# A change to a kernel

A Trainium2 kernel in raw Bass. Each change is traced through the code before it is run; then its result is given, and at the end why.

## The inputs

From the reference program:

~~~python
D_MODEL = 1024
BATCH = 1
SEQ = 512
DEPTH = 1
DEC_BATCH = 8
DEC_SEQ = 8
PAST_LEN = 4096
PAGE_SIZE = 128
HEAD_DIM = 64
N_HEADS_DIFF = 4
DIFF_V_DIM = 2 * HEAD_DIM
N_HEADS_DIL = 8
DIL_PAIRS = ((128, 1), (512, 4), (2048, 16))
WINDOW_MAX = 2048
Q_BLOCK = 128
D_FF = -(-8 * D_MODEL // (3 * 256)) * 256
ROPE_THETA = 10000.0
NORM_EPS = 1e-6
SUBLN_EPS = 1e-5
Q_A_COLS = N_HEADS_DIFF * 2 * HEAD_DIM
V_A_COLS = N_HEADS_DIFF * DIFF_V_DIM
QKV_B_COLS = N_HEADS_DIL * HEAD_DIM
QKV_COLS = 2 * Q_A_COLS + V_A_COLS + 3 * QKV_B_COLS
MIX_WIDTH = V_A_COLS + QKV_B_COLS
SPLIT_POINTS = (Q_A_COLS, 2 * Q_A_COLS, 2 * Q_A_COLS + V_A_COLS,
                2 * Q_A_COLS + V_A_COLS + QKV_B_COLS, 2 * Q_A_COLS + V_A_COLS + 2 * QKV_B_COLS)
SCALE = HEAD_DIM ** -0.5
kernel_name = "hymba_diff_dilated_decode_step"
_drawn_inputs = setup_inputs
def setup_inputs(seed: int = 0) -> dict:
    key = jax.random.key(seed)
    ks = jax.random.split(key, 24)
    f32 = jnp.float32
    n_pages = PAST_LEN // PAGE_SIZE
    n_pool = (5 * DEC_BATCH * n_pages + 3) // 4
    w_buf = min(WINDOW_MAX, PAST_LEN)
    def nrm(k, shape, scale=1.0):
        return scale * jax.random.normal(k, shape, f32)
    page_table = jax.random.permutation(ks[4], n_pool)[:DEC_BATCH * n_pages].reshape(DEC_BATCH, n_pages).astype(jnp.int32)
    return {
        "x_prompt": nrm(ks[0], (BATCH, SEQ, D_MODEL)),
        "x_sample": nrm(ks[1], (DEC_BATCH, DEC_SEQ, D_MODEL)),
        "cache_k_diff": nrm(ks[2], (DEPTH, n_pool, PAGE_SIZE, N_HEADS_DIFF, 2 * HEAD_DIM)),
        "cache_v_diff": nrm(ks[3], (DEPTH, n_pool, PAGE_SIZE, N_HEADS_DIFF, DIFF_V_DIM)),
        "page_table": page_table,
        "state_k_win": nrm(ks[5], (DEPTH, DEC_BATCH, w_buf, N_HEADS_DIL, HEAD_DIM)),
        "state_v_win": nrm(ks[6], (DEPTH, DEC_BATCH, w_buf, N_HEADS_DIL, HEAD_DIM)),
        "norm_attn_g": 1.0 + nrm(ks[7], (DEPTH, D_MODEL), 0.01),
        "w_in": nrm(ks[8], (DEPTH, D_MODEL, QKV_COLS), D_MODEL ** -0.5),
        "lambda_q1": nrm(ks[9], (DEPTH, HEAD_DIM), 0.1),
        "lambda_k1": nrm(ks[10], (DEPTH, HEAD_DIM), 0.1),
        "lambda_q2": nrm(ks[11], (DEPTH, HEAD_DIM), 0.1),
        "lambda_k2": nrm(ks[12], (DEPTH, HEAD_DIM), 0.1),
        "subln_g": 1.0 + nrm(ks[13], (DEPTH, DIFF_V_DIM), 0.01),
        "w_out": nrm(ks[14], (DEPTH, MIX_WIDTH, D_MODEL), MIX_WIDTH ** -0.5),
        "norm_ffn_g": 1.0 + nrm(ks[15], (DEPTH, D_MODEL), 0.01),
        "w_gate": nrm(ks[16], (DEPTH, D_MODEL, D_FF), D_MODEL ** -0.5),
        "w_up": nrm(ks[17], (DEPTH, D_MODEL, D_FF), D_MODEL ** -0.5),
        "w_down": nrm(ks[18], (DEPTH, D_FF, D_MODEL), D_FF ** -0.5),
        "norm_final_g": 1.0 + nrm(ks[19], (D_MODEL,), 0.01),
    }
def setup_inputs(seed=0):
    import zlib
    import numpy as np
    out = dict(_drawn_inputs(seed))
    spreads = {}
    factors = {'norm_attn_g': 5.638,
     'lambda_q1': 6.487,
     'lambda_k1': 8.0,
     'subln_g': 38.311,
     'norm_ffn_g': 32.178,
     'norm_final_g': 31.997,
     'lambda_q2': 8.0,
     'lambda_k2': 8.0}
    for name, (base, spread) in spreads.items():
        noise = np.random.default_rng([zlib.crc32(name.encode()), seed]).standard_normal(out[name].shape)
        drawn = base * np.exp(spread * noise) if base else spread * noise
        out[name] = __import__('jax').numpy.asarray(drawn.astype(out[name].dtype))
    for name, factor in factors.items():
        out[name] = (out[name] * factor).astype(out[name].dtype)
    return out
~~~

## The kernel

This version passes the check below. Parts that the changes do not touch are left out, as marked.

~~~python
import math
import numpy as np
import concourse.bass as bass
from concourse import mybir
F32 = mybir.dt.float32
F32R = mybir.dt.float32r
I32 = mybir.dt.int32
ALU = mybir.AluOpType
ACT = mybir.ActivationFunctionType
AX = mybir.AxisListType
ds = bass.ds
P = 128
D = 1024
KT = D // P
SEQ, DB, DT = 512, 8, 8
NS = DB * DT
NT = SEQ + NS
HALF = NT // 2
NBLK = 5
ROWS = [P, P, P, P, NS]
PAST, PAGE, NPAGES, NPOOL = 4096, 128, 32, 320
WBUF, QKVB = 2048, 512
FF = 2816
FT = FF // P
SCALE = 64 ** -0.5
LAMBDA_INIT = 0.8 - 0.6 * math.exp(-0.3 * 0)
EPS, SUB_EPS = 1e-6, 1e-5
NEG = -1e30
CW = 1408
DOWN_K = FT // 2
DIL = ((128, 1), (512, 4), (2048, 16))
C_COS, C_SIN = 0, NT
C_WMASK = 2 * NT
C_DMASK = C_WMASK + SEQ
C_ID = C_DMASK + SEQ
C_LW = C_ID + P
WPAGES = 10
C_MINI = C_LW + WPAGES * P
C_SECOND = C_MINI + 2 * DT
C_END = C_SECOND + 1
def log_count(delta):
    delta = np.asarray(delta)
    n = sum(((delta >= 0) & (delta <= w) & (delta % d == 0)).astype(np.int64) for w, d in DIL)
    return np.where(n > 0, np.log(np.maximum(n, 1)) / SCALE, NEG).astype(np.float32)
# ... lines 45 to 88 left out
    def landed(self, slots, b, g):
        per_seq = sum(n for n, q in zip(self.dmas, slots) if q == slots[g])
        so_far = sum(n for n, q in zip(self.dmas[:g + 1], slots) if q == slots[g])
        return b * (16 * per_seq) + 16 * so_far
    def pt_slot(self, q):
        return q % 2
    def before(self, slots, b, g):
        same = [q for q in range(g) if slots[q] == slots[g]]
        if same:
            return b, same[-1]
        return b - 1, max(q for q in range(self.groups) if slots[q] == slots[g])
def build(nc, ins, outs):
    from contextlib import ExitStack
    ctx = ExitStack()
    with ctx:
        cursor = [(nc.sbuf_base + 63) // 64 * 64]
        def region(nbytes):
            at = cursor[0]
            cursor[0] += nbytes
            return at
        def at(name, shape, offset, dt=F32):
            return nc.alloc_sbuf_tensor_at(name, shape, dt, offset=offset)
# ... lines 111 to 122 left out
        h_lo = at("h_lo", [P, KT, NT], h0 + KT * NT * 4, F32R)
        a0 = region(2 * FT * NT * 4)
        a_hi = at("a_hi", [P, FT, NT], a0, F32R)
        a_lo = at("a_lo", [P, FT, NT], a0 + FT * NT * 4, F32R)
        f0 = region(4 * NT * 4)
        ffn_tmp = at("ffn_tmp", [P, 4, NT], f0)
# ... lines 129 to 193 left out
        def psum(name, banks):
            return ctx.enter_context(nc.psum_tensor(name, [P, banks, 512], F32))
        main_ps = psum("main_ps", 4)
        tr_ps = psum("tr_ps", 2)
        o_ps = psum("o_ps", 2)
        def sem(name):
            return ctx.enter_context(nc.semaphore(name))
# ... lines 201 to 204 left out
        w_hi_done, w_lo_done, w_used = sem("w_hi_done"), sem("w_lo_done"), sem("w_used")
# ... lines 206 to 228 left out
        e_copied, e_t, e_added = sem("e_copied"), sem("e_t"), sem("e_added")
        sig_done, gate_done, act_done, ahi_done, alo_done = (
            sem("sig_done"), sem("gate_done"), sem("act_done"), sem("ahi_done"), sem("alo_done"))
        y_scaled, y_out = sem("y_scaled"), sem("y_out")
        w_in = ins["w_in"].rearrange("l (k p) c -> p (l k) c", p=P)
# ... lines 234 to 245 left out
        C_OUT, C_GU, C_DOWN, C_ALL = 24, 32, 32 + 2 * FT, 32 + 2 * FT + 16
        N_CONST = 11
        N_STORE = 2 * (2 + 1 + DB)
        UNITS = KT * SEQ // P
        waits_met = sem("waits_met")
        def norm_bank(blk, q):
            return (tr_ps[:, q], main_ps[:, q], main_ps[:, 2 + q])[blk % 3]
        def settle(engine):
            engine.sem_inc(waits_met, 1)
        def load(sp, kd, b, g, keys, first, ids):
# ... lines 256 to 258 left out
            sb, q = kd.before(slots, b, g)
            if not kd.window and g % 2 == 0:
                ids[:] = nc.values_load_multi_w_load_instructions(
                    page_ids[0:1, ds(b * NPAGES + 4 * g, 8)], engines=[sp.engine], min_val=0, max_val=NPOOL - 1,
                    skip_runtime_bounds_check_because="page_table holds numbers of pages in the pool")[1]
            if not (first and g == slot):
                if keys:
                    sp.wait_ge(kd.kt_done, (sb * kd.groups + (q + 1)) * 4)
                else:
                    sp.wait_ge(kd.pv_items, sb * kd.items + (q + 1))
                settle(sp)
            if not kd.window:
                for k in range(4):
                    sp.dma_start(ring[:, slot, k, :], cache[ds(ids[4 * (g % 2) + k], 1)].squeeze(0)).then_inc(landed[slot], 16)
# ... lines 273 to 279 left out
        def load_mini(sp, kd, b, par, keys):
            buf, landed = (k_mini, kd.kmini_landed) if keys else (v_mini, kd.vmini_landed)
            if kd.window:
                src = (kw_s if keys else vw_s)[ds(b, 1), WBUF - DT:WBUF, :].squeeze(0)
            else:
                src = (kd_s if keys else vd_s)[ds(b, 1), :, :].squeeze(0)
            sp.dma_start(buf[0:DT, par, :], src).then_inc(landed[par], 16)
        def sequences(engine, step, between):
            def in_order(kd, first):
                for b in range(first, 2):
                    for g in range(kd.items):
                        step(kd, b, b, g)
                with engine.Fori(1, DB // 2) as i:
                    for j in range(2):
                        for g in range(kd.items):
                            step(kd, i * 2 + j, j, g)
# ... lines 296 to 307 left out
        def has_keys(b):
            return not isinstance(b, int) or b < DB
        def lagged(kd, b, par, g, lag):
            back, item = (1, g - lag) if g >= lag else (2, g - lag + kd.items)
            if isinstance(b, int) and not 0 <= b - back < DB:
                return None
            return b - back, (par + back) % 2, item
        block = ctx.enter_context(nc.Block())
        @block.sync
        def _(sp):
            consts = ins["consts"]
            def chunk(n, j, dst_cols, src, first=False):
                if not first:
                    sp.wait_ge(w_lo_done, n - 1)
                sp.dma_start(w_raw[:, j, 0:dst_cols[0] * P].rearrange("p (k c) -> p k c", c=P), src)\
                    .then_inc(w_landed[j], 16)
            PIECES = 4
            rows = (WBUF - DT) // PIECES
            def shift_window(name, b, q):
                src = ins["state_" + name].rearrange("l b r h d -> (l b) r (h d)")
                dst = outs[name + "_sample"].rearrange("l b r h d -> (l b) r (h d)")
                sp.dma_start(dst[ds(b, 1), q * rows:(q + 1) * rows, :], src[ds(b, 1), DT + q * rows:DT + (q + 1) * rows, :])\
                    .then_inc(copy_done, 16)
            LATE = 4
# ... lines 332 to 341 left out
            def w_in_chunk(n):
                kind, s, t = n // 8, n % 8 // 4, n % 4
                chunk(n, n % 2, (KT,), view[:, :, s, kind, t * P:(t + 1) * P], first=n < 2)
# ... lines 345 to 361 left out
            def store(dst, src):
                sp.dma_start(dst, src).then_inc(new_kv_out, 16)
            def store_new(tok, names, n_evac):
                sp.wait_ge(tok_evac, n_evac)
                for s, (prompt, sample) in enumerate(names):
                    c = slice(512 * s, 512 * s + 512)
                    store(outs[prompt].rearrange("l o (b p) h d -> p (l o b) (h d)", p=P), tok[:, 0:4, c])
                    if s == 0:
                        store(outs[sample].rearrange("l b t h d -> (l b t) (h d)"), tok[0:NS, 4, c])
                    else:
                        dst = outs[sample].rearrange("l b t h d -> (l b) t (h d)")
                        for b in range(DB):
                            store(dst[b, WBUF - DT:WBUF, :], tok[b * DT:(b + 1) * DT, 4, c])
# ... lines 375 to 416 left out
            def gate_up_chunks(t, shifts=None):
                for j, w in enumerate((w_gate, w_up)):
                    chunk(C_GU + t * 2 + j, j, (KT,), w[:, :, ds(t * P, P)])
                    if shifts:
                        shift_window("v_win", shifts[0], shifts[1] + j)
            with sp.Fori(0, LATE) as i:
                for half in range(2):
                    gate_up_chunks(i * 2 + half, (i + (DB - LATE), 2 * half))
            with sp.Fori(2 * LATE, FT) as t:
                gate_up_chunks(t)
            with sp.Fori(0, KT) as m:
                chunk(C_DOWN + m * 2, 0, (DOWN_K,), w_down[:, 0:DOWN_K, ds(m * P, P)])
                chunk(C_DOWN + m * 2 + 1, 1, (DOWN_K,), w_down[:, DOWN_K:FT, ds(m * P, P)])
            yp = outs["y_prompt"].rearrange("o (b p) d -> p (o b) d", p=P)
            ys = outs["y_sample"].rearrange("b t d -> (b t) d")
# ... lines 432 to 438 left out
        def _(pool):
            nc.gpsimd.memset(ones[:, :], 1.0).then_inc(ones_set, 1)
            def split(n, j, width):
                pool.wait_ge(w_hi_done, n + 1)
                nc.gpsimd.tensor_tensor(w_lo[:, j, 0:width], w_raw[:, j, 0:width],
                                        w_hi[:, j, 0:width].bitcast(F32), ALU.subtract).then_inc(w_lo_done, 1)
# ... lines 445 to 462 left out
            def fetch_q(kd, b, j, first):
                if not first:
                    pool.wait_ge(kd.scored, (b - 1) * kd.items)
                settle(pool)
                for c in range(2):
                    rows = slice(64 * c, 64 * c + 64)
                    nc.gpsimd.tensor_copy(q_bd[rows, j, :, DT * c:DT * c + DT],
                                          qT[rows, kd.tile0:kd.tile0 + 4, ds(b * DT + SEQ, DT)])\
                        .then_inc(kd.q_ready, 1)
                    pool.wait_ge(kd.q_ready, b * 2 + (c + 1))
                    settle(pool)
            def head_scale(g):
                r = sub_r[g // 2][:, g % 2, :]
                pool.wait_ge(sub_rstd, 2 * g + 2)
                nc.gpsimd.tensor_tensor(r, r, oT[:, g, 0:SEQ], ALU.mult).then_inc(sub_rstd2, 1)
                pool.wait_ge(sub_rstd2, g + 1)
                nc.gpsimd.tensor_scalar(oT[:, g, 0:SEQ], r, g_sub8, None, ALU.mult).then_inc(sub_norm, 1)
# ... lines 480 to 495 left out
            with pool.Fori(C_DOWN // 2, C_ALL // 2) as i:
                for j in range(2):
                    split(i * 2 + j, j, DOWN_K * P)
        @block.tensor
        def _(pe):
            def product(n, j, act_hi, act_lo, kts, bank, start=True, stop=True, k0=0, gated=None):
                pe.wait_ge(w_lo_done, n + 1)
                for k in range(kts):
                    w = slice(k * P, k * P + P)
                    if gated:
                        pe.wait_ge(gated, k + 1)
                    for wt, act, at_first in ((w_hi, act_hi, True), (w_hi, act_lo, False), (w_lo, act_hi, False)):
                        for c in range(2):
                            last = nc.tensor.matmul(
                                main_ps[:, 2 * bank + c, 0:HALF], wt[:, j, w],
                                act[:, k0 + k, c * HALF:(c + 1) * HALF],
                                start=start and k == 0 and at_first,
                                stop=stop and k == kts - 1 and wt is w_lo)
                last.then_inc(w_used, 1)
                return last
            def tok_transposes(src, m_done):
                for blk in range(NBLK):
                    r = ROWS[blk]
                    dst = tr_ps[0:r, 0, blk * P:(blk + 1) * P] if blk < 4 else tr_ps[0:r, 1, 0:P]
                    last = nc.tensor.transpose(dst, src[:, blk * P:blk * P + r], ident[:, :])
                last.then_inc(m_done, 1)
            def norm_transposes(u, blk):
                r = ROWS[blk]
                pe.wait_ge(xn_done, u + 1)
                if blk >= 3:
                    pe.wait_ge(hlo_done, 2 * (u - 2))
                for kt in range(KT):
                    last = nc.tensor.transpose(norm_bank(blk, kt // 4)[:, (kt % 4) * P:(kt % 4) * P + r],
                                               xn[0:r, u % 2, kt * P:(kt + 1) * P], ident[0:r, 0:r])
                last.then_inc(xn_t, 1)
# ... lines 531 to 534 left out
            def proj(n, j, first=False):
                if not first:
                    pe.wait_ge(tile_free, n - 1)
                product(n, j, h_hi, h_lo, KT, j)
# ... lines 539 to 543 left out
            def turn(m, j, ready, count, first=False):
                pe.wait_ge(ready, count)
                if not first:
                    pe.wait_ge(tok_evac, m)
                tok_transposes(feat[:, j, :], tok_t)
# ... lines 549 to 560 left out
            def proj_v(n, j):
                pe.wait_ge(v_copied, n - 17)
                product(n, j, h_hi, h_lo, KT, j)
# ... lines 564 to 573 left out
            def scores(u):
                T, qb = divmod(u, 4)
                n = (qb + 1) * P
                if u >= 2:
                    pe.wait_ge(masked, u - 1)
                for c in range(2):
                    r = slice(64 * c, 64 * c + 64)
                    last = nc.tensor.matmul(main_ps[:, 2 * (u % 2) + c, 0:n], qT[r, T, qb * P:(qb + 1) * P],
                                            kT[r, T, 0:n], start=True, stop=True)
                last.then_inc(scores_done, 1)
            def transpose_weights(u):
                T, qb = divmod(u, 4)
                pe.wait_ge(weights, u + 1)
                if u >= 1:
                    pe.wait_ge(probs_t_evac, u)
                if u == UNITS // 2:
                    pe.wait_ge(sub_ms, 3)
                for c in range(2 if T >= 4 else 1):
                    for kb in range(qb + 1):
                        last = nc.tensor.transpose(tr_ps[:, c, kb * P:(kb + 1) * P],
                                                   prob[:, u % 4, c, kb * P:(kb + 1) * P], ident[:, :])
                last.then_inc(probs_t, 1)
            def weigh(u):
                T, qb = divmod(u, 4)
                pe.wait_ge(probs_t_evac, u + 1)
                if qb == 0 and T >= 2:
                    pe.wait_ge(o_evac, T - 1)
                    if T < 6:
                        pe.wait_ge(sub_sq_done, T - 1)
                cols = slice(qb * P, (qb + 1) * P)
                for c in range(2 if T >= 4 else 1):
                    for kb in range(qb + 1):
                        if T >= 4:
                            r = slice(64 * c, 64 * c + 64)
                            dst, w = o_ps[r, T % 2, cols], v_tok[:, kb, T * P + 64 * c:T * P + 64 * c + 64]
                        else:
                            dst, w = o_ps[:, T % 2, cols], v_tok[:, kb, T * P:(T + 1) * P]
                        last = nc.tensor.matmul(dst, w, probT[:, u % 2, c, kb * P:(kb + 1) * P],
                                                start=kb == 0, stop=kb == qb)
                last.then_inc(pv_done, 1)
            def sum_squares(g):
                pe.wait_ge(sub_sq_done, g + 1)
                if g:
                    pe.wait_ge(sub_ms, g)
                dst = tr_ps[:, 1, :]
                if g == 3:
                    pe.wait_ge(masked, UNITS - 1)
                    dst = main_ps[:, 0, :]
                nc.tensor.matmul(dst, ones[:, :], sub_sq[:, g % 2, :], start=True, stop=True).then_inc(sub_sum, 1)
            pe.wait_ge(kt_saved, KT)
            pe.wait_ge(rope_done, 2 * KT)
            pe.wait_ge(tok_evac, 2 * KT)
            for step in range(UNITS + 3):
                if step < UNITS:
                    scores(step)
                if 0 <= step - 2 < UNITS:
                    transpose_weights(step - 2)
                if step >= 3:
                    weigh(step - 3)
                if step in (9, 13, 17):
                    sum_squares((step - 9) // 4)
            sum_squares(3)
            def transpose_keys(kd, b, g):
                pe.wait_ge(kd.k_landed[kd.k_slot[g]], kd.landed(kd.k_slot, b, g))
                if g == 0 and not (isinstance(b, int) and b == 0):
                    pe.wait_ge(kd.mini_t_evac, b)
                for f in range(4):
                    if not (isinstance(b, int) and b == 0 and g == 0):
                        pe.wait_ge(kd.kt_dve if f % 2 else kd.kt_act, (b * kd.groups + g) * 2 + (f // 2 - 1))
                    for k in range(kd.sizes[g]):
                        last = nc.tensor.transpose(main_ps[:, f, k * P:(k + 1) * P],
                                                   k_ring[:, kd.k_slot[g], k, f * P:(f + 1) * P], ident[:, :])
                    last.then_inc(kd.kt_done, 1)
            def scores_bank(kd, b, q):
                if q >= 2:
                    pe.wait_ge(kd.s_evac, b * kd.items + (q - 1))
                elif not (isinstance(b, int) and b == 0):
                    pe.wait_ge(kd.s_evac, b * kd.items)
            def score_keys(kd, b, g, par):
                base = (b * kd.groups + g) * 2
                pe.wait_ge(kd.kt_act, base + 2)
                pe.wait_ge(kd.kt_dve, base + 2)
                scores_bank(kd, b, g)
                n = kd.sizes[g] * P
                for f in range(4):
                    last = nc.tensor.matmul(tr_ps[32 * f:32 * f + 32, g % 2, 0:n], q_bd[:, par, f, :],
                                            kt_sb[:, g % 2, f, 0:n], start=True, stop=True)
                last.then_inc(kd.scored, 1)
            def transpose_new_keys(kd, b, par):
                pe.wait_ge(kd.kmini_landed[par], (b - par) * 8 + 16)
                pe.wait_ge(kd.kt_act, (b * kd.groups + kd.groups) * 2 - 1)
                settle(pe)
                for f in range(4):
                    last = nc.tensor.transpose(main_ps[:, 0, f * DT:(f + 1) * DT], k_mini[0:DT, par, f * P:(f + 1) * P],
                                               ident[0:DT, 0:DT])
                last.then_inc(kd.mini_t, 1)
            def score_new_keys(kd, b, par):
                pe.wait_ge(kd.mini_t_evac, b + 1)
                scores_bank(kd, b, kd.groups)
                settle(pe)
                for f in range(4):
                    last = nc.tensor.matmul(tr_ps[32 * f:32 * f + 32, kd.groups % 2, 0:DT], q_bd[:, par, f, :],
                                            km_t[:, f, :], start=True, stop=True)
                last.then_inc(kd.scored, 1)
            def transpose_probs(kd, b, par, q):
                if q == 0:
                    pe.wait_ge(kd.exp_done, b + 1)
                if not (isinstance(b, int) and b == 0 and q == 0):
                    pe.wait_ge(kd.pt_evac, b * kd.items + q)
                settle(pe)
                if q < kd.groups:
                    for k in range(kd.sizes[q]):
                        c = sum(kd.sizes[:q]) * P + k * P
                        last = nc.tensor.transpose(o_ps[:, 0, k * P:(k + 1) * P], s_sb[:, par, c:c + P], ident[:, :])
                else:
                    last = nc.tensor.transpose(o_ps[0:DT, 0, 0:P], s_sb[:, par, kd.pages * P:kd.keys], ident[:, :])
                last.then_inc(kd.pt_done, 1)
            def weigh_values(kd, b, par, q):
                pe.wait_ge(kd.pt_evac, b * kd.items + (q + 1))
                if q == 0 and not (isinstance(b, int) and b == 0):
                    pe.wait_ge(kd.o_copied, b)
                if q < kd.groups:
                    slot = kd.v_slot[q]
                    pe.wait_ge(kd.v_landed[slot], kd.landed(kd.v_slot, b, q))
                    for k in range(kd.sizes[q]):
                        for f in range(4):
                            last = nc.tensor.matmul(o_ps[32 * f:32 * f + 32, 1, 0:P],
                                                    pt_sb[:, kd.pt_slot(q), k, 32 * f:32 * f + 32],
                                                    v_ring[:, slot, k, f * P:(f + 1) * P], start=q == 0 and k == 0, stop=False)
                else:
                    pe.wait_ge(kd.vmini_landed[par], (b - par) * 8 + 16)
                    settle(pe)
                    for f in range(4):
                        last = nc.tensor.matmul(o_ps[32 * f:32 * f + 32, 1, 0:P],
                                                pt_sb[0:DT, kd.pt_slot(q), 0, 32 * f:32 * f + 32],
                                                v_mini[0:DT, par, f * P:(f + 1) * P], start=False, stop=True)
                last.then_inc(kd.pv_items, 1)
            def turn_output(kd, b):
                pe.wait_ge(kd.o_scaled, b + 1)
                nc.tensor.transpose(o_ps[:, 1, P:2 * P], o_row[:, :], ident[:, :]).then_inc(kd.o_t, 1)
            def step(kd, b, par, g):
                if kd is win and isinstance(b, int) and b == 0 and g == 0:
                    pe.wait_ge(diff.mini_t_evac, DB)
                    pe.wait_ge(diff.kt_dve, DB * diff.groups * 2)
                    pe.wait_ge(diff.s_evac, DB * diff.items)
                if has_keys(b) and g == 0:
                    pe.wait_ge(kd.q_ready, b * 2 + 2)
                    settle(pe)
                ended = lagged(kd, b, par, g, 4)
                if ended and ended[2] == kd.items - 1:
                    turn_output(kd, ended[0])
                if has_keys(b):
                    if g < kd.groups:
                        transpose_keys(kd, b, g)
                    else:
                        transpose_new_keys(kd, b, par)
                values = lagged(kd, b, par, g, 3)
                if values:
                    weigh_values(kd, *values)
                probs_of = lagged(kd, b, par, g, 2)
                if probs_of:
                    transpose_probs(kd, *probs_of)
                if has_keys(b):
                    if g < kd.groups:
                        score_keys(kd, b, g, par)
                    else:
                        score_new_keys(kd, b, par)
            pe.wait_ge(o_evac, KT)
            pe.wait_ge(sub_ms, 4)
            def sum_sample_squares():
                pe.wait_ge(diff.o_copied, DB)
                pe.wait_ge(sub_sq_done, 5)
                pe.wait_ge(win.s_evac, win.items)
                nc.tensor.matmul(tr_ps[:, 1, 0:4 * NS], ones[:, :], sub_sq_s[:, :, :].rearrange("p g t -> p (g t)"),
                                 start=True, stop=True).then_inc(sub_sum, 1)
            sequences(pe, step, sum_sample_squares)
            def turn_back(e, j, first=False):
                pe.wait_ge(e_copied, e + 1)
                if not first:
                    pe.wait_ge(e_added, e)
                tok_transposes(y_feat[:, j, :], e_t)
            def out_tile(m, j, first=False):
                if m >= 2:
                    pe.wait_ge(e_copied, m - 1)
                product(m + C_OUT, j, h_hi, h_lo, KT, j, gated=mix_lo if first else None)
            out_tile(0, 0, True)
            out_tile(1, 1)
            turn_back(0, 0, True)
            for m in range(2, KT):
                out_tile(m, m % 2)
                turn_back(m - 1, (m - 1) % 2)
            turn_back(KT - 1, 1)
            pe.wait_ge(e_added, KT)
            for blk in range(NBLK):
                norm_transposes(NBLK + blk, blk)
            pe.wait_ge(hlo_done, 4 * NBLK)
            def gate_up(t, first=False):
                if not first:
                    pe.wait_ge(gate_done, t)
                product(t * 2 + C_GU, 0, h_hi, h_lo, KT, 0)
                if not first:
                    pe.wait_ge(act_done, t)
                product(t * 2 + (C_GU + 1), 1, h_hi, h_lo, KT, 1)
            gate_up(0, True)
            with pe.Fori(1, FT) as t:
                gate_up(t)
            pe.wait_ge(alo_done, FT)
            def down_tile(m, j, first=False):
                if not first:
                    pe.wait_ge(e_copied, m + (KT - 1))
                product(m * 2 + C_DOWN, 0, a_hi, a_lo, DOWN_K, j, stop=False)
                product(m * 2 + (C_DOWN + 1), 1, a_hi, a_lo, DOWN_K, j, start=False, k0=DOWN_K)
            down_tile(0, 0, True)
            down_tile(1, 1, True)
            turn_back(KT, 0)
            with pe.Fori(0, 3) as i:
                down_tile(i * 2 + 2, 0)
                turn_back(i * 2 + (KT + 1), 1)
                down_tile(i * 2 + 3, 1)
                turn_back(i * 2 + (KT + 2), 0)
            turn_back(2 * KT - 1, 1)
        @block.scalar
        def _(act):
            def norm_stats(u, blk):
                r = ROWS[blk]
                nc.scalar.activation(sq_junk[0:r, u % 2, :], x[0:r, blk, :], ACT.Square,
                                     accum_out=ss[0:r, u:u + 1]).then_inc(sumsq_done, 1)
            def norm_root(u, blk):
                r = ROWS[blk]
                act.wait_ge(meansq_done, u + 1)
                nc.scalar.activation(rms[0:r, u:u + 1], ms[0:r, u:u + 1], ACT.Sqrt).then_inc(rms_done, 1)
            def norm_hi(u, blk):
                r = ROWS[blk]
                act.wait_ge(xn_t, u + 1)
                for q in range(2):
                    nc.scalar.activation(h_hi[:, 4 * q:4 * q + 4, blk * P:blk * P + r],
                                         norm_bank(blk, q).rearrange("p (k c) -> p k c", k=4)[:, :, 0:r], ACT.Copy)\
                        .then_inc(hhi_done, 1)
            def split_hi(n, j, half, width=D, first=False):
                act.wait_ge(w_landed[j], half * 16 + 16)
                if not first:
                    act.wait_ge(w_used, n - 1)
                    act.wait_ge(w_lo_done, n - 1)
                nc.scalar.activation(w_hi[:, j, 0:width], w_raw[:, j, 0:width], ACT.Copy).then_inc(w_hi_done, 1)
            for blk in range(NBLK):
                act.wait_ge(x_in[blk], 16)
                if blk >= 2:
                    act.wait_ge(sumsq_done, blk - 1)
                norm_stats(blk, blk)
                if blk:
                    norm_root(blk - 1, blk - 1)
            norm_root(NBLK - 1, NBLK - 1)
            split_hi(0, 0, 0, first=True)
            split_hi(1, 1, 0, first=True)
            for blk in range(NBLK):
                norm_hi(blk, blk)
            act.wait_ge(lam_step, 2)
            nc.scalar.activation(lam_exp, lam_sum, ACT.Exp).then_inc(lam_e, 1)
            def rotate_halves(n, j, first=False):
                act.wait_ge(w_used, n + 1)
                if not first:
                    act.wait_ge(rope_done, n - 1)
                for q in range(4):
                    s = slice(32 * q, 32 * q + 32)
                    d = slice(32 * (q ^ 1), 32 * (q ^ 1) + 32)
                    last = nc.scalar.activation(rot[d, j, :].rearrange("p (c n) -> p c n", c=2),
                                                main_ps[s, 2 * j:2 * j + 2, 0:HALF], ACT.Copy)
                last.then_inc(rot_done, 1)
            def evac_tok(m, dst, t):
                act.wait_ge(tok_t, m + 1)
                nc.scalar.activation(dst[:, 0:4, ds(t * P, P)], tr_ps[:, 0, :].rearrange("p (b c) -> p b c", b=4), ACT.Copy)
                nc.scalar.activation(dst[0:NS, 4:5, ds(t * P, P)], tr_ps[0:NS, 1:2, 0:P], ACT.Copy).then_inc(tok_evac, 1)
            for n in (0, 1):
                split_hi(n + 2, n, 1)
                rotate_halves(n, n, True)
            with act.Fori(1, 4) as i:
                for j in range(2):
                    split_hi(i * 2 + (2 + j), j, i + 1)
                    rotate_halves(i * 2 + j, j)
            split_hi(10, 0, 5)
            rotate_halves(8, 0)
            with act.Fori(0, 3) as i:
                split_hi(i * 2 + 11, 1, i + 5)
                rotate_halves(i * 2 + 9, 1)
                evac_tok(i * 2, k_tok, i * 2)
                split_hi(i * 2 + 12, 0, i + 6)
                rotate_halves(i * 2 + 10, 0)
                evac_tok(i * 2 + 1, k_tok, i * 2 + 1)
            split_hi(17, 1, 8)
            rotate_halves(15, 1)
            evac_tok(6, k_tok, 6)
            evac_tok(7, k_tok, 7)
            def copy_v(t, j):
                act.wait_ge(w_used, t + 17)
                act.wait_ge(tok_t, t + 7)
                nc.scalar.activation(feat[:, j, :].rearrange("p (c n) -> p c n", c=2), main_ps[:, 2 * j:2 * j + 2, 0:HALF],
                                     ACT.Copy).then_inc(v_copied, 1)
            act.wait_ge(kt_saved, KT)
            split_hi(18, 0, 9)
            copy_v(0, 0)
            with act.Fori(0, 2) as i:
                split_hi(i * 2 + 19, 1, i + 9)
                copy_v(i * 2 + 1, 1)
                evac_tok(i * 2 + 8, v_tok, i * 2)
                split_hi(i * 2 + 20, 0, i + 10)
                copy_v(i * 2 + 2, 0)
                evac_tok(i * 2 + 9, v_tok, i * 2 + 1)
            split_hi(23, 1, 11)
            for t in (5, 6, 7):
                copy_v(t, t % 2)
                evac_tok(7 + t, v_tok, t - 1)
            evac_tok(15, v_tok, 7)
            def expo(u):
                n = (u % 4 + 1) * P
                act.wait_ge(neg_max, u + 1)
                for c in range(2):
                    k = 2 * (u % 4) + c
                    last = nc.scalar.activation(prob[:, u % 4, c, 0:n], prob[:, u % 4, c, 0:n], ACT.Exp,
                                                bias=pneg[:, k:k + 1], scale=SCALE, accum_out=pden[:, k:k + 1])
                last.then_inc(probs, 1)
            def evac_probs(u):
                n = (u % 4 + 1) * P
                act.wait_ge(probs_t, u + 1)
                if u >= 2:
                    act.wait_ge(pv_done, u - 1)
                c = 2 if u // 4 >= 4 else 1
                nc.scalar.activation(probT[:, u % 2, 0:c, 0:n], tr_ps[:, 0:c, 0:n], ACT.Copy).then_inc(probs_t_evac, 1)
            def evac_out(T):
                act.wait_ge(pv_done, T * 4 + 4)
                nc.scalar.activation(oT[:, T, 0:SEQ], o_ps[:, T % 2, :], ACT.Copy).then_inc(o_evac, 1)
                if T < 4:
                    if T >= 2:
                        act.wait_ge(sub_sum, T - 1)
                    nc.scalar.activation(sub_sq[:, T % 2, :], o_ps[:, T % 2, :], ACT.Square).then_inc(sub_sq_done, 1)
            for step in range(UNITS + 3):
                if 0 <= step - 2 < UNITS:
                    evac_probs(step - 2)
                if step < UNITS:
                    expo(step)
                if step >= 3 and (step - 3) % 4 == 3:
                    evac_out((step - 3) // 4)
            act.wait_ge(sub_ms, 4)
            for r in sub_r:
                nc.scalar.activation(r[:, :, :], r[:, :, :], ACT.Sqrt).then_inc(sub_rms, 1)
            def evac_keys(kd, b, g):
                for f in (0, 2):
                    act.wait_ge(kd.kt_done, (b * kd.groups + g) * 4 + (f + 1))
                    if kd is win and isinstance(b, int) and b == 0:
                        act.wait_ge(diff.scored, DB * diff.items)
                    if f == 0:
                        if g >= 2:
                            act.wait_ge(kd.scored, b * kd.items + (g - 1))
                        elif not (isinstance(b, int) and b == 0):
                            act.wait_ge(kd.scored, b * kd.items)
                    n = kd.sizes[g] * P
                    nc.scalar.activation(kt_sb[:, g % 2, f, 0:n], main_ps[:, f, 0:n], ACT.Copy).then_inc(kd.kt_act, 1)
            def evac_new_keys(kd, b):
                act.wait_ge(kd.mini_t, b + 1)
                nc.scalar.activation(km_t[:, :, :], main_ps[:, 0, 0:4 * DT].rearrange("p (f t) -> p f t", t=DT), ACT.Copy)\
                    .then_inc(kd.mini_t_evac, 1)
            def evac_probs_t(kd, b, q):
                act.wait_ge(kd.pt_done, b * kd.items + (q + 1))
                if q >= 2:
                    act.wait_ge(kd.pv_items, b * kd.items + (q - 1))
                elif not (isinstance(b, int) and b == 0):
                    act.wait_ge(kd.pv_items, b * kd.items + (q - 1 if kd.items % 2 == 0 else 0))
                if q < kd.groups:
                    n = kd.sizes[q]
                    dst, src = pt_sb[:, kd.pt_slot(q), 0:n, :], o_ps[:, 0, 0:n * P].rearrange("p (k c) -> p k c", c=P)
                else:
                    dst, src = pt_sb[0:DT, kd.pt_slot(q), 0, :], o_ps[0:DT, 0, 0:P]
                nc.scalar.activation(dst, src, ACT.Copy).then_inc(kd.pt_evac, 1)
            def exps(kd, b, par):
                act.wait_ge(kd.bias_done, b + 1)
                nc.scalar.activation(s_sb[:, par, 0:kd.keys], s_sb[:, par, 0:kd.keys], ACT.Exp, scale=SCALE,
                                     bias=s_bias[:, par:par + 1], accum_out=s_den[:, par:par + 1]).then_inc(kd.exp_done, 1)
            def step(kd, b, par, g):
                if has_keys(b):
                    if g < kd.groups:
                        evac_keys(kd, b, g)
                    else:
                        evac_new_keys(kd, b)
                probs_of = lagged(kd, b, par, g, 2)
                if probs_of:
                    evac_probs_t(kd, probs_of[0], probs_of[2])
                before = lagged(kd, b, par, g, 0)
                if g == 0 and before:
                    exps(kd, before[0], before[1])
                if kd is win and isinstance(b, int) and b == DB and g < 2:
                    act.wait_ge(win.scored, DB * win.items)
                    split_hi(24 + g, g, 12)
            act.wait_ge(w_lo_done, 24)
            def root_sample_squares():
                act.wait_ge(diff.o_written, DB)
                nc.scalar.activation(sub_sq_s[:, :, :], oT[:, 0:4, SEQ:NT], ACT.Square).then_inc(sub_sq_done, 1)
                act.wait_ge(sub_ms, 5)
                nc.scalar.activation(sub_r_s[:, :], sub_r_s[:, :], ACT.Sqrt).then_inc(sub_rms, 1)
            sequences(act, step, root_sample_squares)
            act.wait_ge(win.o_written, DB)
            act.wait_ge(sub_norm, 5)
            for g in range(KT):
                nc.scalar.activation(h_hi[:, g, :], oT[:, g, :], ACT.Copy).then_inc(mix_hi, 1)
            def copy_e(e, j, chunks, first=False):
                act.wait_ge(w_used, chunks)
                if not first:
                    act.wait_ge(e_t, e - 1)
                nc.scalar.activation(y_feat[:, j, :].rearrange("p (c n) -> p c n", c=2), main_ps[:, 2 * j:2 * j + 2, 0:HALF],
                                     ACT.Copy).then_inc(e_copied, 1)
            for e in range(KT):
                split_hi(e + 26, e % 2, 13 + e // 2)
                copy_e(e, e % 2, C_OUT + e + 1, e < 2)
            act.wait_ge(e_added, KT)
# ... lines 986 to 994 left out
            def sigmoid(t, j, first=False):
                act.wait_ge(w_used, t * 2 + (C_GU + 1))
                if not first:
                    act.wait_ge(act_done, t - 1)
                nc.scalar.activation(ffn_tmp[:, j, :].rearrange("p (c n) -> p c n", c=2), main_ps[:, 0:2, 0:HALF],
                                     ACT.Sigmoid).then_inc(sig_done, 1)
            def act_high(t, j):
                act.wait_ge(act_done, t + 1)
                nc.scalar.activation(a_hi[:, ds(t, 1), :].squeeze(1), ffn_tmp[:, 2 + j, :], ACT.Copy).then_inc(ahi_done, 1)
            def gate_turn(t, j, first=False, width=D):
                split_hi(t * 2 + (C_GU + 2), 0, t + (C_GU // 2 + 1), width)
                sigmoid(t, j, first)
                split_hi(t * 2 + (C_GU + 3), 1, t + (C_GU // 2 + 1), width)
                act_high(t, j)
            gate_turn(0, 0, True)
            gate_turn(1, 1, True)
            with act.Fori(1, FT // 2 - 1) as i:
                for j in range(2):
                    gate_turn(i * 2 + j, j)
            gate_turn(FT - 2, 0)
            gate_turn(FT - 1, 1, width=DOWN_K * P)
            act.wait_ge(alo_done, FT)
            def down_turn(m, j, last=False):
                if not last:
                    for c in range(2):
                        split_hi(m * 2 + (C_DOWN + 2 + c), c, m + (C_DOWN // 2 + 1), DOWN_K * P)
                copy_e(m + KT, j, m * 2 + (C_DOWN + 2))
            down_turn(0, 0)
# ... lines 1023 to 1039 left out
        def _(dve):
            V = nc.vector
            def norm_mean(u, blk):
                r = ROWS[blk]
                dve.wait_ge(sumsq_done, u + 1)
                V.tensor_scalar(ms[0:r, u:u + 1], ss[0:r, u:u + 1], 1.0 / D, EPS, ALU.mult, ALU.add).then_inc(meansq_done, 1)
            def norm_rstd(u, blk):
                r = ROWS[blk]
                dve.wait_ge(rms_done, u + 1)
                V.reciprocal(rstd[0:r, u:u + 1], rms[0:r, u:u + 1]).then_inc(rstd_done, 1)
                dve.wait_ge(rstd_done, u + 1)
            def norm_rows(u, blk):
                r = ROWS[blk]
                norm_rstd(u, blk)
                if blk >= 2:
                    dve.wait_ge(xn_t, u - 1)
                V.scalar_tensor_tensor(out=xn[0:r, u % 2, :], in0=x[0:r, blk, :], scalar=rstd[0:r, u:u + 1],
                                       in1=g_rows[0:r, :], op0=ALU.mult, op1=ALU.mult).then_inc(xn_done, 1)
            def norm_lo(u, blk):
                r = ROWS[blk]
                for q in range(2):
                    dve.wait_ge(hhi_done, 2 * u + q + 1)
                    s = (slice(None), slice(4 * q, 4 * q + 4), slice(blk * P, blk * P + r))
                    V.tensor_tensor(h_lo[s], norm_bank(blk, q).rearrange("p (k c) -> p k c", k=4)[:, :, 0:r],
                                    h_hi[s].bitcast(F32), ALU.subtract).then_inc(hlo_done, 1)
            def norm_blocks(u0):
                for blk in range(NBLK):
                    norm_mean(u0 + blk, blk)
                    if blk:
                        norm_rows(u0 + blk - 1, blk - 1)
                norm_lo(u0, 0)
                norm_rows(u0 + NBLK - 1, NBLK - 1)
                for blk in range(1, NBLK):
                    norm_lo(u0 + blk, blk)
# ... lines 1074 to 1087 left out
            def two(ap):
                return ap.rearrange("p (c n) -> p c n", c=2)
            def rope(n, j, dst):
                dve.wait_ge(rot_done, n + 1)
                V.tensor_tensor(two(dst), main_ps[:, 2 * j:2 * j + 2, 0:HALF], two(rope_cs[:, 0, :]), ALU.mult)\
                    .then_inc(tile_free, 1)
                V.tensor_tensor(rot[:, j, :], rot[:, j, :], rope_cs[:, 1, :], ALU.mult).then_inc(rope_sin, 1)
                dve.wait_ge(rope_sin, n + 1)
                dve.wait_ge(tile_free, n + 1)
                V.tensor_tensor(dst, dst, rot[:, j, :], ALU.add).then_inc(rope_done, 1)
# ... lines 1098 to 1139 left out
            def head_mean(g):
                dve.wait_ge(sub_sum, g + 1)
                src = main_ps[:, 0, :] if g == 3 else tr_ps[:, 1, :]
                V.tensor_scalar(sub_r[g // 2][:, g % 2, :], src, 1.0 / P, SUB_EPS, ALU.mult, ALU.add).then_inc(sub_ms, 1)
# ... lines 1144 to 1152 left out
            def evac_keys(kd, b, g):
                for f in (1, 3):
                    dve.wait_ge(kd.kt_done, (b * kd.groups + g) * 4 + (f + 1))
                    if kd is win and isinstance(b, int) and b == 0:
                        dve.wait_ge(diff.scored, DB * diff.items)
                    if f == 1:
                        if g >= 2:
                            dve.wait_ge(kd.scored, b * kd.items + (g - 1))
                        elif not (isinstance(b, int) and b == 0):
                            dve.wait_ge(kd.scored, b * kd.items)
                    n = kd.sizes[g] * P
                    V.tensor_copy(kt_sb[:, g % 2, f, 0:n], main_ps[:, f, 0:n]).then_inc(kd.kt_dve, 1)
            def keep_scores(kd, b, par, q):
# ... lines 1166 to 1168 left out
                elif kd is win and isinstance(b, int) and b == 1:
                    dve.wait_ge(diff.pt_done, DB * diff.items)
                if not (isinstance(b, int) and b < 2):
                    dve.wait_ge(kd.pt_done, (b - 2) * kd.items + (q + 1))
                settle(dve)
# ... lines 1174 to 1182 left out
            def find_bias(kd, b, par):
                dve.wait_ge(kd.s_evac, (b + 1) * kd.items)
                V.tensor_reduce(row_max, g_max[:, 0:kd.items], AX.X, ALU.max).then_inc(kd.row_max, 1)
                dve.wait_ge(kd.row_max, b + 1)
                V.tensor_scalar(s_bias[:, par:par + 1], row_max, -SCALE, None, ALU.mult).then_inc(kd.bias_done, 1)
            def scale_output(kd, b, par):
                dve.wait_ge(kd.exp_done, b + 1)
                V.reciprocal(s_rden, s_den[:, par:par + 1]).then_inc(kd.fac_done, 1)
                dve.wait_ge(kd.fac_done, b * 2 + 1)
                if kd.window:
                    V.tensor_copy(s_fac[:, 0:1], s_rden).then_inc(kd.fac_done, 1)
                else:
                    V.tensor_tensor(s_fac[:, 0:1], s_rden, sign, ALU.mult).then_inc(kd.fac_done, 1)
                dve.wait_ge(kd.fac_done, b * 2 + 2)
                dve.wait_ge(kd.pv_items, (b + 1) * kd.items)
                V.tensor_scalar(o_row[:, :], o_ps[:, 1, 0:P], s_fac[:, 0:1], None, ALU.mult).then_inc(kd.o_scaled, 1)
# ... lines 1199 to 1234 left out
            def norm_samples():
                dve.wait_ge(sub_sum, 5)
                V.tensor_scalar(sub_r_s[:, :], tr_ps[:, 1, 0:4 * NS], 1.0 / P, SUB_EPS, ALU.mult, ALU.add)\
                    .then_inc(sub_ms, 1)
                dve.wait_ge(sub_rms, 3)
                V.reciprocal(sub_r_s[:, :], sub_r_s[:, :]).then_inc(sub_rstd, 1)
                dve.wait_ge(sub_rstd, 9)
                V.scalar_tensor_tensor(out=oT[:, 0:4, SEQ:NT], in0=oT[:, 0:4, SEQ:NT], scalar=g_sub8,
                                       in1=sub_r_s[:, :].rearrange("p (g t) -> p g t", g=4), op0=ALU.mult, op1=ALU.mult)\
                    .then_inc(sub_norm, 1)
# ... lines 1245 to 1248 left out
            def residual(e, m):
                dve.wait_ge(e_t, e + 1)
                V.tensor_tensor(x[:, 0:4, ds(m * P, P)], x[:, 0:4, ds(m * P, P)],
                                tr_ps[:, 0, :].rearrange("p (b c) -> p b c", b=4), ALU.add)
                V.tensor_tensor(x[0:NS, 4:5, ds(m * P, P)], x[0:NS, 4:5, ds(m * P, P)], tr_ps[0:NS, 1:2, 0:P], ALU.add)\
                    .then_inc(e_added, 1)
# ... lines 1255 to 1258 left out
            def swiglu(t, j):
                dve.wait_ge(sig_done, t + 1)
                s = ffn_tmp[:, j, :]
                V.tensor_tensor(two(s), two(s), main_ps[:, 0:2, 0:HALF], ALU.mult).then_inc(gate_done, 1)
                dve.wait_ge(w_used, t * 2 + (C_GU + 2))
                dve.wait_ge(gate_done, t + 1)
                V.tensor_tensor(two(ffn_tmp[:, 2 + j, :]), two(s), main_ps[:, 2:4, 0:HALF], ALU.mult).then_inc(act_done, 1)
                dve.wait_ge(ahi_done, t + 1)
                V.tensor_tensor(a_lo[:, ds(t, 1), :].squeeze(1), ffn_tmp[:, 2 + j, :],
                                a_hi[:, ds(t, 1), :].squeeze(1).bitcast(F32), ALU.subtract).then_inc(alo_done, 1)
            swiglu(0, 0)
            swiglu(1, 1)
            with dve.Fori(1, FT // 2) as i:
                for j in range(2):
                    dve.wait_ge(alo_done, i * 2 + (j - 1))
                    swiglu(i * 2 + j, j)
            with dve.Fori(0, KT) as m:
# ... lines 1276 to 1285 left out
_INS = ["x_prompt", "x_sample", "cache_k_diff", "cache_v_diff", "page_table", "state_k_win", "state_v_win",
        "norm_attn_g", "w_in", "lambda_q1", "lambda_k1", "lambda_q2", "lambda_k2", "subln_g", "w_out",
        "norm_ffn_g", "w_gate", "w_up", "w_down", "norm_final_g"]
_OUTS = [("y_prompt", (1, 512, 1024)), ("y_sample", (8, 8, 1024)),
# ... lines 1290 to 1293 left out
def kernel(**inputs):
# ... lines 1295 to 1301 left out
    for name, a in arrays.items():
        ins[name[3:]] = nc.dram_tensor(name, a.shape, mybir.dt.from_np(a.dtype), kind="ExternalInput").ap()
    for name, shape in _OUTS:
        outs[name] = nc.dram_tensor(f"out_{name}", shape, F32, kind="ExternalOutput").ap()
# ... lines 1306 to 1309 left out
~~~

## The check

Each version is built for the chip and then run in the instruction-level simulator with its race detector on. The run must end, and the outputs must be finite and agree with the reference within bounds. A version can fail by a data race, a semaphore race, a deadlock, NaN or inf, wrong values, a read of memory that it has not written, or a refusal by the build. The simulator fills memory that was never written with NaN and refuses most reads of bytes that still belong to an earlier tile.

## Change 1, to the kernel above

~~~diff
--- before.py
+++ after.py
@@ -777,11 +777,14 @@
             gate_up(0, True)
             with pe.Fori(1, FT) as t:
                 gate_up(t)
-            pe.wait_ge(alo_done, FT)
             def down_tile(m, j, first=False):
                 if not first:
                     pe.wait_ge(e_copied, m + (KT - 1))
+                if first:
+                    pe.wait_ge(alo_done, DOWN_K)
                 product(m * 2 + C_DOWN, 0, a_hi, a_lo, DOWN_K, j, stop=False)
+                if first:
+                    pe.wait_ge(alo_done, FT)
                 product(m * 2 + (C_DOWN + 1), 1, a_hi, a_lo, DOWN_K, j, start=False, k0=DOWN_K)
             down_tile(0, 0, True)
             down_tile(1, 1, True)
~~~

### Trace

1. The diff has three parts, all on the tensor queue. It removes `pe.wait_ge(alo_done, FT)` before the down tiles. In `down_tile` with `first=True` it adds `pe.wait_ge(alo_done, DOWN_K)` before the first half product, and `pe.wait_ge(alo_done, FT)` before the second half. Touched are semaphore `alo_done`, SBUF `a_hi`/`a_lo`, and `main_ps` banks 0 to 3. No shape, operand or name is new.

2. Constants: FT = 22, DOWN_K = 11, C_GU = 32, C_DOWN = 32 + 44 = 76. `down_tile(0, 0, True)` runs product 76 (k 0 to 10) and product 77 (k 11 to 21), both into banks 0 and 1. `down_tile(1, 1, True)` runs products 78 and 79 into banks 2 and 3.

3. Are the activations read by product 76 complete? It reads `act[:, k0 + k, ...]` for rows 0 to 10. DVE writes `a_lo` row t and increments `alo_done` to t+1, after `dve.wait_ge(ahi_done, t + 1)` covered `a_hi` row t. A value of 11 therefore covers rows 0 to 10 in both tensors. Product 77 reads rows 11 to 21 behind `alo_done >= 22`. The operand reads are covered.

4. Can the lower threshold be met ambiguously? Only DVE's `swiglu` increments `alo_done`, once per t. From t=2 on, each trip first waits for `alo_done >= t - 1`, and `act_high(t)` reaches it through `ahi_done`. The count only rises, with no clear in the printed lines, so thresholds 11 and 22 are both sound.

5. Could the new placement deadlock? ACT's last turn, t=21, is `split_hi(76)`, `sigmoid(21)`, `split_hi(77)`, `act_high(21)`. `split_hi(76)` needs `w_used >= 75`, given by gate product 74. `split_hi(77)` needs `w_used >= 76`, given by up product 75. Neither needs a down product, so DVE can finish `alo_done = 22` while PE waits in the middle of tile 0. There is no cycle.

6. The removed wait also protected PSUM. Who reads banks 0 and 1 last? Gate product 74 (t=21) writes them. `sigmoid(21)` on ACT reads `main_ps[:, 0:2, 0:HALF]` once `w_used >= 75`. DVE then reads the same banks in `V.tensor_tensor(two(s), two(s), main_ps[:, 0:2, 0:HALF], ALU.mult)`, incrementing `gate_done` to 22. Before the change, `alo_done >= 22` followed both reads.

7. What does PE wait for now between product 74 and product 76? `gate_up(21)` has `gate_done >= 21` before 74 and `act_done >= 21` before 75; both concern t=20. Then come `alo_done >= 11`, which concerns t=10, and `w_lo_done >= 77` inside product 76.

8. Could `w_lo_done >= 77` order the reads indirectly? The 77th increment is the pool's split of chunk 76, which waits for `w_hi_done >= 77`, given by `split_hi(76)`. In `gate_turn`, that call precedes `sigmoid(21)`. Its own waits are `w_landed`, `w_used >= 75` and `w_lo_done >= 75`. The whole chain can finish with neither `sigmoid(21)` nor the t=21 DVE multiply complete. The split that does follow the sigmoid is 77, needed only by the second half.

9. In the steady loop, the next gate product is held by `pe.wait_ge(gate_done, t)`. For product 76 there is no corresponding `gate_done >= 22`. Up product 75 stands between and may consume enough time in practice, but PE's program order says nothing about ACT or DVE having finished. Product 76's first matmul, `start=True`, writes bank 0 while the t=21 reads remain unordered. The Trainium skill's PSUM page says different engines accessing one bank and quadrant together collide, and that the hardware does not arbitrate.

10. Banks 2 and 3: the DVE up read for t=21 precedes `alo_done = 22`. Tile 0's second half waits for that value, and product 78 follows it on PE, so those banks are guarded. ACT's `copy_e(8)` waits for `w_used >= 78`, the end of tile 0, so it does not read a half-built sum. Product 77 continues the bank 0/1 group with `start=False`, and no write intervenes.

11. Weighing: operands, counts and progress hold. The defect is the missing order between product 76's writes to banks 0 and 1 and the two t=21 reads by ACT and DVE. Likely timing would leave the values correct, yet a detector that follows semaphore order should report the pair. The forecast is a data race on `main_ps` at the first down product.

Verdict before the run: it fails with a data race (chance of passing: 7 in 100).

### Result

The version failed with a data race.

~~~text
PsumBankConflict: PSUM bank conflict (core 0): PE WRITE(main_ps) and the earlier Activation READ(main_ps) both use PSUM bank 0, partitions 0-31, and nothing orders them: the earlier instruction is Activation instruction #705 and engine PE is only synchronized with Activation instructions through #704.
Prior Instruction I-10105 : ACT Activation wait:S[act_done]>=20 out=[dt.float32@ffn_tmp_62_set+576:[[2304, 128], [1, 576]]] in=[dt.float32@main_ps_set:[[2048, 128], [512, 2], [1, 288]], 0, 1, 0] func=ActivationFunctionType.Sigmoid  update:S[sig_done]++1
Current Instruction I-8024 :  PE Matmult wait:S[w_lo_done]>=77 out=[dt.float32@main_ps_set:[[2048, 128], [1, 288]]] in=[dt.float32r@a_hi_60_set:[[12672, 128], [1, 288]], dt.float32r@w_hi_56_set:[[2816, 128], [1, 128]]] start_tensor_calc=True stop_tensor_calc=False tile_size=(128, 128) tile_position=(0, 0) 
~~~

## Trying a fix

Step 9 found it. `Activation` #705, waiting for `act_done>=20`, is `sigmoid(21)`; the `PE` write waiting for `w_lo_done>=77` is product 76 in bank 0. The repair must supply `gate_done >= FT`, which also covers the DVE read and bank 1.

~~~diff
--- before.py
+++ after.py
@@ -782,4 +782,5 @@
                     pe.wait_ge(e_copied, m + (KT - 1))
                 if first:
+                    pe.wait_ge(gate_done, FT)
                     pe.wait_ge(alo_done, DOWN_K)
                 product(m * 2 + C_DOWN, 0, a_hi, a_lo, DOWN_K, j, stop=False)
~~~

The DVE multiply that brings `gate_done` to 22 first waits for `sig_done >= 22`, so the new wait orders product 76 after both reads of banks 0 and 1. `swiglu(21)` needs only products 74 and 75 to get there, so no cycle forms. The second half keeps `alo_done >= FT`. The remaining risk is a semaphore race on `w_used` or `alo_done`, but their uncounted increments follow the counted ones in queue order. Chance of passing: 93 in 100.

The patched version passed the check.

The passing run confirms that `gate_done >= FT` supplies the missing order, and the patch cures the fault; the patched version was not run on a chip. For `gate_done` 22, "needs only products 74 and 75" names one too many: 75 is not needed. The DVE has by then waited for `alo_done >= 20`, so `alo_done >= 11` holds nothing back; overlap with `split_hi(77)`, `act_high(21)` and the rest of `swiglu(21)` remains.

## Why change 1 failed

The deciding rule is in the message and on the Trainium skill's PSUM page: two engines in one bank and quadrant must be ordered. Before the change, `alo_done >= 22` followed `ahi_done`, `act_done`, `gate_done` and `sig_done` for t=21, hence both reads. Overlap on a chip would raise `PSUM_COLLISION` and could corrupt the read.

The trace in hindsight. The forecast was right. Steps 7 and 8 decided it and hold: they list what still holds product 76 and where the 77th `w_lo_done` comes from. The message names the ACT read only; the DVE multiply of step 9 is equally unordered by the code, and the patched version orders both. Its passing run agrees with steps 3, 5 and 10 on the operands, progress and banks 2 and 3, though the lower threshold of step 4 is already met once `gate_done >= 22` holds. Step 11's remark that values would likely stay correct is a timing guess, not run.

To carry over. When a wait on finished operands is lowered or moved later, list the PSUM reads it also ordered, and check that the next matmul into those banks is still ordered after every such read, by a wait of its own or through a chain of waits, and not only after an instruction issued before the read.
